# Rebalancing weight splits and the early expert steps: attention-phase chunk spacing, a later w_ple_gate load and split, and a PSUM copy-out moved between engines

A Trainium2 kernel in raw Bass, reviewed for correctness before it was run.

## The reference

~~~python
import math
import jax, jax.numpy as jnp
from jax import lax
import numpy as np
D_MODEL = 1024
BATCH = 1
SEQ = 512
DEPTH = 1
DEC_BATCH = 1
DEC_SEQ = 1024
PAST_LEN = 128
HEAD_DIM = 64
H_A = 8
KV_A = 2
G_A = H_A // KV_A
H_B = 8
KV_B = 2
G_B = H_B // KV_B
D_A = H_A * HEAD_DIM
D_B = H_B * HEAD_DIM
D_MIX = D_A + D_B
IN_COLS = (H_A + 2 * KV_A + H_B + 2 * KV_B) * HEAD_DIM
WINDOW = 128
BLOCK = 128
KSPAN = BLOCK + 2 * WINDOW
NUM_BUCKETS = 32
MAX_DISTANCE = 128
GRID_W = 64
ROPE_THETA = 10000.0
AX_PAIRS = HEAD_DIM // 4
N_EXPERTS = 16
CAPACITY_FACTOR = 2
D_EXPERT = 512
D_PLE = 256
EPS = 1e-6
NEG = -1e30
kernel_name = "hymba_hybrid_encoder_ec_moe"
def rmsnorm(x, g):
    xf = x.astype(jnp.float32)
    r = lax.rsqrt(jnp.mean(xf * xf, axis=-1, keepdims=True) + EPS)
    return (xf * r).astype(x.dtype) * g
def t5_bucket(rel):
    nb = NUM_BUCKETS // 2
    ret = jnp.where(rel > 0, nb, 0)
    n = jnp.abs(rel)
    max_exact = nb // 2
    large = max_exact + (jnp.log(jnp.maximum(n, 1).astype(jnp.float32) / max_exact)
                         / math.log(MAX_DISTANCE / max_exact) * (nb - max_exact)).astype(jnp.int32)
    large = jnp.minimum(large, nb - 1)
    return ret + jnp.where(n < max_exact, n, large)
def window_sink_attention(q, k, v, sink, rel_bias):
    B, T, _ = q.shape
    q = q.reshape(B, T, KV_A, G_A, HEAD_DIM)
    k = k.reshape(B, T, KV_A, HEAD_DIM)
    v = v.reshape(B, T, KV_A, HEAD_DIM)
    pad = ((0, 0), (WINDOW, WINDOW), (0, 0), (0, 0))
    kp = jnp.pad(k, pad)
    vp = jnp.pad(v, pad)
    nb = T // BLOCK
    scale = HEAD_DIM ** -0.5
    qi = jnp.arange(BLOCK)[:, None]
    kj = jnp.arange(KSPAN)[None, :]
    rel = kj - WINDOW - qi
    band = jnp.abs(rel) <= WINDOW
    bias = rel_bias.astype(jnp.float32)[t5_bucket(rel)]
    bias = bias.transpose(2, 0, 1).reshape(KV_A, G_A, BLOCK, KSPAN)
    sink_f = sink.astype(jnp.float32).reshape(KV_A, G_A)[None, :, :, None, None]
    def one_block(i):
        start = i * BLOCK
        qb = lax.dynamic_slice_in_dim(q, start, BLOCK, axis=1)
        kb = lax.dynamic_slice_in_dim(kp, start, KSPAN, axis=1)
        vb = lax.dynamic_slice_in_dim(vp, start, KSPAN, axis=1)
        s = jnp.einsum('bqhgd,bkhd->bhgqk', qb, kb,
                       preferred_element_type=jnp.float32) * scale + bias
        kpos = start - WINDOW + jnp.arange(KSPAN)
        valid = band & ((kpos >= 0) & (kpos < T))[None, :]
        s = jnp.where(valid, s, NEG)
        m = jnp.maximum(jnp.max(s, axis=-1, keepdims=True), sink_f)
        e = jnp.exp(s - m)
        p = e / (jnp.sum(e, axis=-1, keepdims=True) + jnp.exp(sink_f - m))
        return jnp.einsum('bhgqk,bkhd->bqhgd', p.astype(vb.dtype), vb)
    o = lax.map(one_block, jnp.arange(nb))
    return o.transpose(1, 0, 2, 3, 4, 5).reshape(B, T, D_A)
def axial_rope_tables(T):
    rows = T // GRID_W
    row = jnp.repeat(jnp.arange(rows), GRID_W).astype(jnp.float32)
    col = jnp.tile(jnp.arange(GRID_W), rows).astype(jnp.float32)
    freqs = ROPE_THETA ** (-jnp.arange(AX_PAIRS, dtype=jnp.float32) / AX_PAIRS)
    ang = jnp.concatenate([row[:, None] * freqs, col[:, None] * freqs], axis=-1)
    return jnp.cos(ang), jnp.sin(ang)
def apply_rope(x, cos, sin):
    B, T, H, _ = x.shape
    xr = x.astype(jnp.float32).reshape(B, T, H, HEAD_DIM // 2, 2)
    x0, x1 = xr[..., 0], xr[..., 1]
    c = cos[None, :, None, :]
    s = sin[None, :, None, :]
    out = jnp.stack([x0 * c - x1 * s, x0 * s + x1 * c], axis=-1)
    return out.reshape(B, T, H, HEAD_DIM).astype(x.dtype)
def axial_qknorm_attention(q, k, v, gq, gk):
    B, T, _ = q.shape
    q = rmsnorm(q.reshape(B, T, H_B, HEAD_DIM), gq)
    k = rmsnorm(k.reshape(B, T, KV_B, HEAD_DIM), gk)
    v = v.reshape(B, T, KV_B, HEAD_DIM)
    cos, sin = axial_rope_tables(T)
    q = apply_rope(q, cos, sin).reshape(B, T, KV_B, G_B, HEAD_DIM)
    k = apply_rope(k, cos, sin)
    scale = HEAD_DIM ** -0.5
    nb = T // BLOCK
    def one_block(i):
        qb = lax.dynamic_slice_in_dim(q, i * BLOCK, BLOCK, axis=1)
        s = jnp.einsum('bqhgd,bkhd->bhgqk', qb, k,
                       preferred_element_type=jnp.float32) * scale
        p = jax.nn.softmax(s, axis=-1)
        return jnp.einsum('bhgqk,bkhd->bqhgd', p.astype(v.dtype), v)
    o = lax.map(one_block, jnp.arange(nb))
    return o.transpose(1, 0, 2, 3, 4, 5).reshape(B, T, D_B)
def expert_choice_moe(h, w_router, w_gate, w_up, w_down):
    B, T, D = h.shape
    N = B * T
    cap = CAPACITY_FACTOR * N // N_EXPERTS
    hf = h.reshape(N, D)
    logits = jnp.einsum('nd,de->ne', hf, w_router, preferred_element_type=jnp.float32)
    aff = jax.nn.softmax(logits, axis=-1)
    gates, idx = lax.top_k(aff.T, cap)
    xe = hf[idx]
    a = jnp.einsum('ecd,edf->ecf', xe, w_gate)
    u = jnp.einsum('ecd,edf->ecf', xe, w_up)
    ye = jnp.einsum('ecf,efd->ecd', jax.nn.silu(a) * u, w_down)
    ye = gates[..., None].astype(ye.dtype) * ye
    out = jnp.zeros_like(hf).at[idx].add(ye)
    return out.reshape(B, T, D)
def run_trunk(x, p, g_attn, w_in, sink_a, rel_bias, gq_b, gk_b, g_out_a, g_out_b, w_out,
              g_ffn, w_router, w_gate, w_up, w_down, g_ple, w_ple_gate, w_ple_proj, g_final):
    splits = np.cumsum([D_A, KV_A * HEAD_DIM, KV_A * HEAD_DIM, D_B, KV_B * HEAD_DIM])
    for i in range(DEPTH):
        h = rmsnorm(x, g_attn[i])
        proj = h @ w_in[i]
        qa, ka, va, qb, kb, vb = jnp.split(proj, splits, axis=-1)
        oa = window_sink_attention(qa, ka, va, sink_a[i], rel_bias)
        ob = axial_qknorm_attention(qb, kb, vb, gq_b[i], gk_b[i])
        mixed = jnp.concatenate([rmsnorm(oa, g_out_a[i]), rmsnorm(ob, g_out_b[i])], axis=-1)
        x = x + mixed @ w_out[i]
        x = x + expert_choice_moe(rmsnorm(x, g_ffn[i]), w_router[i], w_gate[i], w_up[i], w_down[i])
        gate = jax.nn.sigmoid(rmsnorm(x, g_ple[i]) @ w_ple_gate[i])
        x = x + gate * (p[i] @ w_ple_proj[i])
    return rmsnorm(x, g_final)
def setup_inputs(seed: int = 0) -> dict:
    key = jax.random.key(seed)
    ks = jax.random.split(key, 24)
    f = jnp.float32
    def nrm(k, shape, scale):
        return jax.random.normal(k, shape, f) * scale
    def gain(k, shape):
        return 1.0 + 0.02 * jax.random.normal(k, shape, f)
    return {
        "x_prompt": nrm(ks[0], (BATCH, SEQ, D_MODEL), 1.0),
        "x_sample": nrm(ks[1], (DEC_BATCH, DEC_SEQ, D_MODEL), 1.0),
        "p_prompt": nrm(ks[2], (DEPTH, BATCH, SEQ, D_PLE), 1.0),
        "p_sample": nrm(ks[3], (DEPTH, DEC_BATCH, DEC_SEQ, D_PLE), 1.0),
        "g_attn": gain(ks[4], (DEPTH, D_MODEL)),
        "w_in": nrm(ks[5], (DEPTH, D_MODEL, IN_COLS), D_MODEL ** -0.5),
        "sink_a": nrm(ks[6], (DEPTH, H_A), 0.5),
        "rel_bias": nrm(ks[7], (NUM_BUCKETS, H_A), 0.5),
        "gq_b": gain(ks[8], (DEPTH, HEAD_DIM)),
        "gk_b": gain(ks[9], (DEPTH, HEAD_DIM)),
        "g_out_a": gain(ks[10], (DEPTH, D_A)),
        "g_out_b": gain(ks[11], (DEPTH, D_B)),
        "w_out": nrm(ks[12], (DEPTH, D_MIX, D_MODEL), D_MIX ** -0.5),
        "g_ffn": gain(ks[13], (DEPTH, D_MODEL)),
        "w_router": nrm(ks[14], (DEPTH, D_MODEL, N_EXPERTS), D_MODEL ** -0.5),
        "w_gate": nrm(ks[15], (DEPTH, N_EXPERTS, D_MODEL, D_EXPERT), D_MODEL ** -0.5),
        "w_up": nrm(ks[16], (DEPTH, N_EXPERTS, D_MODEL, D_EXPERT), D_MODEL ** -0.5),
        "w_down": nrm(ks[17], (DEPTH, N_EXPERTS, D_EXPERT, D_MODEL), D_EXPERT ** -0.5),
        "g_ple": gain(ks[18], (DEPTH, D_MODEL)),
        "w_ple_gate": nrm(ks[19], (DEPTH, D_MODEL, D_MODEL), D_MODEL ** -0.5),
        "w_ple_proj": nrm(ks[20], (DEPTH, D_PLE, D_MODEL), D_PLE ** -0.5),
        "g_final": gain(ks[21], (D_MODEL,)),
    }
def reference(x_prompt, x_sample, p_prompt, p_sample, g_attn, w_in, sink_a, rel_bias, gq_b, gk_b,
              g_out_a, g_out_b, w_out, g_ffn, w_router, w_gate, w_up, w_down, g_ple, w_ple_gate,
              w_ple_proj, g_final):
    y_prompt = run_trunk(x_prompt, p_prompt, g_attn, w_in, sink_a, rel_bias, gq_b, gk_b, g_out_a,
                         g_out_b, w_out, g_ffn, w_router, w_gate, w_up, w_down, g_ple, w_ple_gate,
                         w_ple_proj, g_final)
    y_sample = run_trunk(x_sample, p_sample, g_attn, w_in, sink_a, rel_bias, gq_b, gk_b, g_out_a,
                         g_out_b, w_out, g_ffn, w_router, w_gate, w_up, w_down, g_ple, w_ple_gate,
                         w_ple_proj, g_final)
    return (y_prompt, y_sample)
_drawn_inputs = setup_inputs
def setup_inputs(seed=0):
    import zlib
    import numpy as np
    out = dict(_drawn_inputs(seed))
    spreads = {}
    factors = {'sink_a': 8.0,
     'gq_b': 4.538,
     'gk_b': 4.208,
     'g_out_a': 4.457,
     'g_out_b': 4.335,
     'g_ffn': 4.518,
     'g_ple': 8.0,
     'g_final': 2.746}
    for name, (base, spread) in spreads.items():
        noise = np.random.default_rng([zlib.crc32(name.encode()), seed]).standard_normal(out[name].shape)
        drawn = base * np.exp(spread * noise) if base else spread * noise
        out[name] = __import__('jax').numpy.asarray(drawn.astype(out[name].dtype))
    for name, factor in factors.items():
        out[name] = (out[name] * factor).astype(out[name].dtype)
    return out
~~~

## The kernel before

This version passed the check below.

Parts that the change does not touch are left out, as marked.

~~~python
from contextlib import ExitStack
import numpy as np
import concourse.bass as bass
from concourse import mybir
F32 = mybir.dt.float32
F32R = mybir.dt.float32r
U32 = mybir.dt.uint32
ALU = mybir.AluOpType
ACT = mybir.ActivationFunctionType
AX = mybir.AxisListType
P = 128
T_SAMPLE, T_PROMPT = 1024, 512
TOKENS = T_SAMPLE + T_PROMPT
TILES = TOKENS // P
SAMPLE_TILES = T_SAMPLE // P
D = 1024
KC = D // P
HD = 64
HEADS = 8
KV = 2
GROUP = HEADS // KV
QKV = 2 * (HEADS + 2 * KV) * HD
QK_B = (HEADS + KV) * HD
BANK = 512
SCALE = HD ** -0.5
BUCKETS = 32
SPAN = 3 * P
REL = 4 * P
NEG = -1e30
EXPERTS = 16
D_EXPERT = 512
D_PLE = 256
PROMPT_ROW = 32
EPS = 1e-6
GRID_W = 64
ROPE_THETA = 10000.0
class Arena:
# ... lines 38 to 42 left out
    def sb(self, name, shape, dt=F32):
        return self.ctx.enter_context(self.nc.sbuf_tensor(f"{self.stage}_{name}", shape, dt))
# ... lines 45 to 49 left out
    def ps(self, name, shape, dt=F32):
        return self.ctx.enter_context(self.nc.psum_tensor(f"{self.stage}_{name}", shape, dt))
    def sem(self, name):
        self.held.append(self.nc.alloc_semaphore(f"{self.stage}_{name}"))
# ... lines 54 to 76 left out
class Weights:
    def __init__(self, a, name, chunks, cols, ring, hi=None, lo=None, raw=None):
        self.chunks, self.cols, self.ring = chunks, cols, ring
        self.raw = a.sb(f"{name}_raw", [P, ring, cols]) if raw is None else raw
# ... lines 81 to 90 left out
    def high(self, act, k):
        act.wait_ge(self.landed[k % self.ring], 16 * (k // self.ring + 1))
        act.activation(self.hi[:, k, :], self.raw[:, k % self.ring, :], ACT.Copy).then_inc(self.hi_made, 1)
    def low(self, dve, k, ago=None):
        dve.wait_ge(self.hi_made, (k if ago is None else ago) + 1)
        dve.tensor_tensor(self.lo[:, k, :], self.raw[:, k % self.ring, :], self.hi[:, k, :].bitcast(F32),
                          ALU.subtract).then_inc(self.lo_made, 1)
FC = D_EXPERT // P
UNIT = FC * BANK
RAW = 6
# ... lines 101 to 131 left out
def project_inputs(nc, kept, unit, x, xT, w_in, g_attn, gqk, rope, rel_bias, hot, outside, qT_d, kT_d, v_d, rel_rows_d, rel_d, ahead):
    RING = 4
    FEED = 3
    ROUNDS = 5
    with ExitStack() as ctx:
# ... lines 137 to 188 left out
        A_SQ, A_V, A_KA_HI, A_Q_HI, A_QB_HI, A_KB_HI, A_STEPS = 1, 2, 3, 4, 5, 6, 6
        V_SUM, V_NORM, V_GAIN, V_COS, V_SINE, V_SINO, V_ROT, V_KA_LO, V_QA_LO, V_QB_LO, V_KB_LO, V_STEPS = (
# ... lines 191 to 310 left out
        def _(act):
            def high(t, s):
                act.wait_ge(xT_landed[s], (t - s) * 8 + 16)
                if not isinstance(t, int) or t >= 2:
                    act.wait_ge(mm_done, (t - 1) * 3)
                act.activation(h_hi[:, s, :, :], xT_sb[:, s], ACT.Copy).then_inc(h_hi_made, 1)
            def square(t, s):
                act.wait_ge(x_landed[s], (t - s) * 8 + 16)
# ... lines 319 to 323 left out
            def high_w(k):
                act.wait_ge(w_landed[k % RING], 16 * (k // RING + 1))
                act.activation(w_hi[:, k, :], w_raw[:, k % RING, :], ACT.Copy, scale=g_col[:, k:k + 1]).then_inc(w_hi_made, 1)
            def high_first_w():
                act.wait_ge(w_landed[0], 16)
                for c in range(QKV // BANK):
                    cols = slice(c * BANK, (c + 1) * BANK)
                    act.activation(w_hi[:, 0, cols], w_raw[:, 0, cols], ACT.Copy, scale=g_col[:, 0:1]).then_inc(
                        w_hi_made if c == QKV // BANK - 1 else block_hi_made, 1)
            def post_middle(t, s):
# ... lines 334 to 336 left out
                if not isinstance(t, int) or t >= 2:
                    act.wait_ge(v_stored[s], (t - s) * 8)
                act.activation(v_sb[:, s, :], vba(s), ACT.Copy, scale=rinv[:, s, 0:1]).then_inc(act_step, 1)
            def post(t, s):
                if not isinstance(t, int) or t >= 1:
# ... lines 342 to 349 left out
                act.activation(q_hl[:, HEADS:, 0, :], qg[:, 0:BANK].rearrange("p (h d) -> p h d", d=HD),
                               ACT.Copy).then_inc(act_step, 1)
                act.activation(k_hl[:, KV:, 0, :], qg[:, BANK:].rearrange("p (h d) -> p h d", d=HD),
                               ACT.Copy).then_inc(act_step, 1)
            def copy_out(t, s):
                for r in range(ROUNDS):
# ... lines 356 to 360 left out
                    out = qT[:, 4 * r:4 * r + 4, :] if r < 4 else kT[:]
                    act.activation(out, p_qk[:, (s + r) % 2, :, :], ACT.Copy).then_inc(qk_copied, 1)
            high(0, 0)
            act.wait_ge(g_landed, 16)
# ... lines 365 to 478 left out
        def _(pe):
            PASSES = ((h_hi, w_hi), (h_hi, w_lo), (h_lo, w_hi))
            def chunk(s, c, first, last, after=None):
                cols = slice(c * BANK, (c + 1) * BANK)
                for k in range(first, last):
# ... lines 484 to 552 left out
class AttentionAhead:
# ... lines 554 to 576 left out
    def reserve(self, ctx):
        ctx.enter_context(self.nc.sbuf_tensor("ahead", [P, (self.nc.sbuf_top - self.low) // 4], F32, side="right"))
# ... lines 579 to 633 left out
def attend(nc, kept, unit, qT_d, kT_d, v_d, ahead, mixed_d, w_next, out_w, ring, ring_low, following):
    with ExitStack() as ctx:
# ... lines 636 to 644 left out
        T, N, FIRST_PROMPT = T_SAMPLE, TILES, SAMPLE_TILES
# ... lines 646 to 682 left out
        t_done = sem("t_done")
        t_out = sems("t_out", 2)
        sp_turn, dve_turn = sem("sp_turn"), sem("dve_turn")
        A, B = 0, 1
        pv_done = [sem(f"pv_done{g}") for g in "ab"]
        oT_out = [sem(f"oT_out{g}") for g in "ab"]
        o_turned = [sem(f"o_turned{g}") for g in "ab"]
        o_made = [sem(f"o_made{g}") for g in "ab"]
        o_squared = [sem(f"o_squared{g}") for g in "ab"]
        meaned = [sem(f"meaned{g}") for g in "ab"]
        rooted = [sem(f"rooted{g}") for g in "ab"]
        mixed_made = [sem(f"mixed_made{g}") for g in "ab"]
        stored = ahead.stored
        z_made, e_made, den_made, share_made = sem("z_made"), sem("e_made"), sem("den_made"), sems("share_made", 2)
        w = Weights(a, "w_out", KC, D, KC, *out_parts(out_w), out_parts(ring)[1])
        a.begin()
        block = ctx.enter_context(nc.Block())
        VALUES_B_STEPS = (3, 4, 5, 6, 7, HEADS + 1)
        LATE_STEPS = range(2, 7)
        def copy_late(eng, bank, copy, i, j):
            if is_start(i) and j in LATE_STEPS and (j - LATE_STEPS[0]) % 2 == bank:
                r = j - LATE_STEPS[0]
                eng.wait_ge(late_turned, r + 1)
                copy(late_qT[:, 4 * r:4 * r + 4, :] if r < 4 else late_kT[:], (p_o, p_ot)[bank][:]).then_inc(late_copied[bank], 1)
        SPLIT_ORDER = (5, 6, 7, 0, 1, 2, 3, 4)
        next_mT = p_s[:, 0, :].rearrange("p (k q) -> p k q", k=KC)
        def split_next(part, i, j):
            for tile, first, chunks in ((FIRST_PROMPT - 1, 4, (5, 6, 7)), (FIRST_PROMPT, 4, (0, 1, 2, 3)), (FIRST_PROMPT + 1, 4, (4,))):
                if isinstance(i, int) and i == tile and first <= j < first + len(chunks):
                    part(chunks[j - first], SPLIT_ORDER.index(chunks[j - first]))
        def edges(first, last):
            return (1 if first else 0), (2 if last else 3)
        def is_start(i):
            return isinstance(i, int) and i == 0
        def turned_at(j):
            return (0, j - 2) if j >= 2 else (-1, 14 + j)
        def ahead_of(part, first):
            return sample if first else part
        def run(engine, tile):
            with engine.Fori(0, (SAMPLE_TILES - 2) // 2) as m:
                tile(sample, m * 2 + 1, 1, False, False)
                tile(sample, m * 2 + 2, 0, False, False)
            tile(sample, SAMPLE_TILES - 1, 1, False, True)
            for i in range(FIRST_PROMPT, N):
                tile(prompt, i, i % 2, i == FIRST_PROMPT, i == N - 1)
        @block.sync
        def _(sp):
            def load(i, s, first, last):
                lo, hi = edges(first, last)
                row = i * P if isinstance(i, int) else sp.snap(i * P)
                left = (i - 1) * P if isinstance(i, int) else sp.snap(i * P - P)
                src = lambda at, size: slice(at, at + size) if isinstance(i, int) else bass.ds(at, size)
                if not isinstance(i, int) or i >= 2:
                    sp.wait_ge(qk_done, i * 16 - 16)
                    sp.wait_ge(pv_done[A], i - 1)
                    sp.sem_inc(sp_turn, 1)
                sp.dma_start(q_sb[s][:].bitcast(F32).rearrange("p h q -> p (h q)"), qT_d[src(row, P), :]).then_inc(
# ... lines 740 to 812 left out
        def _(pe):
# ... lines 814 to 842 left out
            def turn(part, i, head, first, last):
                pe.wait_ge(exp_done, i * 16 + head + 1)
                lo, hi = edges(first, last) if head < HEADS else (0, 4)
                for r in range(part.rounds(head)):
                    n = part.round_of(head, r)
                    if not (is_start(i) and n < 2):
                        pe.wait_ge(t_out[n % 2], part.half(i) + n // 2)
                    for b in range(lo, hi):
                        at = (4 * r + b) * P
                        last_mm = pe.transpose(p_t[:, n % 2, b, :].bitcast(F32R), probs_r[:, head % 4, at:at + P], ident_r[:])
                    last_mm.then_inc(t_done, 1)
            def values(v_all, g, blocks, begin, end):
                for b in blocks:
# ... lines 856 to 866 left out
            def values_b(part, i, j):
                if j == 3:
                    for b in range(2):
                        pe.wait_ge(t_out[b], part.half(i + 1))
                    pe.wait_ge(oT_out[A], i + 1)
                at = VALUES_B_STEPS.index(j)
# ... lines 873 to 878 left out
            def turn_late(r):
# ... lines 880 to 884 left out
                mm.then_inc(late_turned, 1)
            def tile(part, i, s, first, last):
                start = is_start(i)
                for j in range(2 * HEADS):
# ... lines 889 to 900 left out
                    if HEADS + 3 <= j < HEADS + 6:
# ... lines 902 to 904 left out
                        if j == HEADS + 3:
                            for b in range(2):
                                pe.wait_ge(t_out[b], part.half(i) + HEADS // 2)
                            if not start:
                                pe.wait_ge(oT_out[B], i)
# ... lines 910 to 946 left out
        def copy_turned(eng, bank, part, i, head, first, last, copy):
            kv, g = head % HEADS // GROUP, head % GROUP
            for r in range(part.rounds(head)):
                n = part.round_of(head, r)
                if n % 2 != bank:
                    continue
                eng.wait_ge(t_done, part.ago(i) + n + 1)
                if head < HEADS:
                    lo, hi = edges(first, last)
                    if head < 2 and not is_start(i):
                        eng.wait_ge(pv_done[A], i)
                    copy(pT_a[:, lo:hi, kv, g, :], p_t[:, bank, lo:hi, :]).then_inc(t_out[bank], 1)
                else:
                    if head < HEADS + 2 and not is_start(i):
                        eng.wait_ge(pv_done[B], i)
                    copy(pT_b[:, 4 * r:4 * r + 4, kv, g, :], p_t[:, bank, :, :]).then_inc(t_out[bank], 1)
        def copy_of_step(eng, bank, part, i, j, first, last, copy):
            back, head = turned_at(j)
# ... lines 965 to 973 left out
        def _(act):
            def copy(out, in_):
                return act.activation(out, in_, ACT.Copy)
            def exponentials(part, i, s, head, first, last):
                lo, hi = edges(first, last)
                act.wait_ge(ntop_done, i * 16 + head + 1)
                if head >= 4:
                    act.wait_ge(t_done, part.ago(i) + part.round_of(head - 4) + part.rounds(head - 4))
                elif not is_start(i):
                    old = ahead_of(part, first)
                    act.wait_ge(t_done, old.ago(i) - (old.per_tile - old.round_of(head + 12) - old.rounds(head + 12)))
                if head < HEADS:
                    src, dst = s_a[:, head % 2, lo * P:hi * P], probs[:, head % 4, lo * P:hi * P]
# ... lines 987 to 994 left out
            def out_of_psum(i, g, fresh):
# ... lines 996 to 998 left out
                copy(oT[g][:], p_o[:]).then_inc(oT_out[g], 1)
            def tile(part, i, s, first, last):
                start = is_start(i)
                for j in range(2 * HEADS):
# ... lines 1003 to 1019 left out
            def high_next(t):
                act.wait_ge(next_turned, t + 1)
                if t == 0:
                    act.wait_ge(w.lo_made, KC)
                act.activation(following.m_hi[:, t, :, :], next_mT, ACT.Copy).then_inc(next_hi, 1)
            for head in (14, 15):
                copy_turned(act, 0, prompt, N - 1, head, False, False, copy)
# ... lines 1027 to 1032 left out
        def _(dve):
# ... lines 1034 to 1071 left out
            def share_b(i, s):
                dve.wait_ge(exp_done, i * 16 + 16)
                dve.reciprocal(share[B][:], total[:, s, HEADS:]).then_inc(share_made[B], 1)
            def tile(part, i, s, first, last):
                start = is_start(i)
                for j in range(2 * HEADS):
# ... lines 1078 to 1162 left out
class ExpertsStart:
    SPLIT = 3
    def __init__(self, nc, kept, ctx, ring, raw_landed, expert_rows, ident_r, late, inputs_low):
        a = Arena(nc, ctx, "edge", kept)
        low = nc.sbuf_base
        S = 2 * T_SAMPLE // EXPERTS
# ... lines 1169 to 1178 left out
    def high(self, act, n):
        act.wait_ge(self.raw_landed[n], 16)
        act.activation(self.w_hi[:, n], self.raw[:, n], ACT.Copy).then_inc(self.hi_made, 1)
    def low_part(self, dve, n):
        dve.wait_ge(self.hi_made, n + 1)
        dve.tensor_tensor(self.w_lo[:, n], self.raw[:, n], self.w_hi[:, n].bitcast(F32), ALU.subtract).then_inc(
            self.lo_made, 1)
    def turn_x(self, pe):
        pe.wait_ge(self.rows.xs_landed, 16)
        for r in range(2):
            for b in range(4):
                k = 4 * r + b
                mm = pe.transpose(self.p_t[:, r, b * self.S:(b + 1) * self.S].bitcast(F32R),
                                  self.rows.rows_r[:, 0, k * P:(k + 1) * P], self.ident_r[:])
            mm.then_inc(self.t_done, 1)
    def x_high(self, act):
        for r in range(2):
            act.wait_ge(self.t_done, r + 1)
            act.activation(self.xT_hi[:, 4 * r:4 * r + 4, :], self.p_t[:, r, :].rearrange("p (k c) -> p k c", c=self.S),
                           ACT.Copy).then_inc(self.x_hi_made, 1)
    def x_low(self, dve):
        for r in range(2):
            dve.wait_ge(self.x_hi_made, r + 1)
            dve.tensor_tensor(self.xT_lo[:, 4 * r:4 * r + 4, :], self.p_t[:, r, :].rearrange("p (k c) -> p k c", c=self.S),
                              self.xT_hi[:, 4 * r:4 * r + 4, :].bitcast(F32), ALU.subtract).then_inc(self.t_out, 1)
def mix_and_route(nc, kept, open_block, start, unit, inputs, out_w, ring, g_ffn, w_router, pT, w_pp, acc_d, h_d, ple_d, gates, slots,
                  experts_w, raw_landed, expert_rows, stored, ple_stored):
    CAP, HALF = 2 * T_SAMPLE // EXPERTS, 2 * T_PROMPT // EXPERTS
    LIST_ROWS = 3 * 32 + EXPERTS
    S_HALF, P_HALF = T_SAMPLE // 2, T_PROMPT // 2
    AHEAD = 4
    PC = D_PLE // P
    with ExitStack() as ctx:
# ... lines 1212 to 1257 left out
        N = TILES
        def run(engine, step, last):
            for t in range(1, 4):
                step(t, t % 2)
# ... lines 1262 to 1272 left out
        SEARCHES = ((0, EXPERTS, S_HALF, CAP), (32, EXPERTS, S_HALF, CAP), (64, 32 + EXPERTS, P_HALF, HALF))
        ROUNDS = [size // 8 for _, _, _, size in SEARCHES]
        OPS = [3 * n - 1 for n in ROUNDS]
# ... lines 1276 to 1366 left out
        def _(act):
            def high(t, s):
                act.wait_ge(mT_made, t + 1)
                if later(t, 2):
                    act.wait_ge(mm_done, (t - 1) * 2)
                act.activation(m_hi[:, s, :, :], p_mT[:], ACT.Copy).then_inc(m_hi_made, 1)
            def square(t, s):
                act.wait_ge(x1_made, t + 1)
# ... lines 1375 to 1378 left out
            def copy_hT(t):
                act.wait_ge(hT_made, t + 1)
                if later(t, 1):
                    act.wait_ge(logits_made, t)
                act.activation(hT[:], p_hT[:], ACT.Copy).then_inc(hT_out, 1)
            def softmax(t):
                act.wait_ge(ntop_made, t + 1)
# ... lines 1386 to 1396 left out
            def split_p(t):
                if t == 0:
                    act.wait_ge(p_landed, 16)
                if t >= AHEAD:
                    act.wait_ge(ple_done, t - AHEAD + 1)
                act.activation(pT_hi[:, t % AHEAD], pT_sb[:, t], ACT.Copy).then_inc(pT_hi_made, 1)
            def out_p(t):
                s = ple_slot(t)
                act.wait_ge(ple_done, t + 1)
                if t >= AHEAD:
                    act.wait_ge(ple_stored[t % AHEAD], t // AHEAD * 16)
                act.activation(ple[:, t % AHEAD, :], p_big[:, s, :], ACT.Copy).then_inc(ple_out, 1)
                if t + AHEAD < N:
                    split_p(t + AHEAD)
# ... lines 1411 to 1693 left out
class TailInputs:
    X = 4
# ... lines 1696 to 1709 left out
def experts(nc, kept, block, start, unit, h_d, acc_d, w_gate, w_up, w_down, gates, slots, ring, raw_landed, expert_rows, w_pg, pg_hi, pg_lo, pg_raw,
            g_ple, following, ple_stored):
    S, R = 2 * T_SAMPLE // EXPERTS, 2 * T_PROMPT // EXPERTS
    E = EXPERTS
    SPLIT, PER = start.SPLIT, 6
    UNITS = PER * E
    X_ROUNDS, H_ROUNDS = 3, 2
    ROUNDS = X_ROUNDS + H_ROUNDS
    with ExitStack() as ctx:
# ... lines 1719 to 1744 left out
        a.join()
        def is_int(e):
            return isinstance(e, int)
        def first_unit(e):
            return 0 if is_int(e) and e == 0 else e * PER - 2
        def first_pair(e):
            return 0 if is_int(e) and e == 0 else e * (PER // 2) - 1
        def units(e):
            if is_int(e) and e == 0:
                return [(j, j, j) for j in range(4)]
            if is_int(e) and e == E:
                return [(4, UNITS - 2, 4), (5, UNITS - 1, 5)]
            return [(j, e * PER - 2 + j, 4 + j) for j in range(PER)]
        def inside(e):
            return not is_int(e) or 0 <= e < E
        def later(e, n):
            return not is_int(e) or e >= n
        def x_round(e):
            return 0 if is_int(e) and e == 0 else e * ROUNDS - H_ROUNDS
        def h_round(e):
            return (E - 1) * ROUNDS + X_ROUNDS if is_int(e) and e == E - 1 else e * ROUNDS + 2 * X_ROUNDS
        def down_done(e):
            return UNITS - 1 if is_int(e) and e == E - 1 else e * PER + PER + 3
        def is_last(e):
            return is_int(e) and e == E - 1
        def hidden_parts(e):
            return (last_hT_hi, last_hT_lo) if is_last(e) else (hT_hi, hT_lo)
        PG_OF = {2: range(0, 5), E - 1: range(5, KC)}
        def scatter_at(e, half):
            return 4 * (E - 2) + 4 * half + 2 * (e - E + 2) + 2 if e >= E - 2 else 4 * e + 2 * half + 2
        def over_steps(engine, step):
            for e in (0, 1, 2):
                step(e)
            with engine.Fori(3, E - 1) as e:
                step(e)
        @block.sync
        def _(sp):
            def step(e):
                for j, n, at in units(e):
                    if is_int(n) and n < RAW:
                        continue
                    src = expert_unit(w_gate, w_up, w_down, e if is_int(e) else sp.snap(e), j)
                    sp.wait_ge(pair_done, (n - RAW) // 2 + 1 if is_int(n) else
                               first_pair(e) + j // 2 - RAW // 2 + 1)
                    sp.sem_inc(sp_turn, 1)
                    sp.dma_start(raw[:, at % RAW], src).then_inc(raw_landed[at % RAW], 16)
            following.load_gain(sp, g_ple)
            for e in (0, 1):
                step(e)
            sp.wait_ge(start.ple_out, TILES)
            sp.wait_ge(t_out, 2)
            for done in ple_stored:
                sp.wait_ge(done, 16 * TILES // len(ple_stored))
            for half in range(2):
                sp.dma_start(pg_raw[:, 4 * half:4 * half + 4, :],
                             w_pg.rearrange("(k p) c -> p k c", p=P)[:, 4 * half:4 * half + 4, :]).then_inc(pg_landed, 16)
            with sp.Fori(2, E) as e:
                step(e)
            step(E)
            sp.wait_ge(pair_done, 3 * E - 2)
            sp.wait_ge(ys_added, 16 * E)
            following.load_first(sp, acc_d)
            sp.wait_ge(following.x_landed[0], 16)
            for t in range(1, following.X):
                following.load(sp, acc_d, t)
        @block.gpsimd
        def _(pool):
            def gather(e):
                pool.wait_ge(t_done, x_round(e - 1) + X_ROUNDS)
                expert_rows.gather_sample(pool, e)
                expert_rows.gather_prompt(pool, e)
            def scatter(e, half):
                y, added, rows, col = ((ys, ys_added, S, e), (yr, yr_added, R, PROMPT_ROW + e))[half]
                if e == E - 1:
                    y = (last_ys, last_yr)[half]
                pool.wait_ge(weighed, scatter_at(e, half))
                if e:
                    pool.wait_ge(added, 16 * e)
                pool.indirect_dma_start(out=acc_d, out_offset=bass.IndirectOffsetOnAxis(
                    ap=slots[0:rows, col:col + 1], axis=0), in_=y, in_offset=None,
                    compute_op=ALU.add).then_inc(added, 16)
            for e in range(1, 3):
                gather(e)
            for e in range(E - 2):
# ... lines 1829 to 1843 left out
        def _(act):
            def split_pg(k):
                act.wait_ge(pg_landed, 32)
                act.wait_ge(following.g_landed, 16)
                act.activation(pg_hi[:, k, :], pg_raw[:, k, :], ACT.Copy, scale=following.g[:, k:k + 1]).then_inc(
                    pg_hi_made, 1)
            def split(e, t):
# ... lines 1851 to 1853 left out
                act.wait_ge(raw_landed[at % RAW], landed_count(e, t) * 16)
                if later(n, SPLIT):
                    act.wait_ge(unit_done, n - (SPLIT - 1))
                act.activation(w_hi[:, at % SPLIT], raw[:, at % RAW], ACT.Copy).then_inc(hi_made, 1)
            def x_high(e):
                for r in range(2):
                    act.wait_ge(t_done, x_round(e) + r + 1)
                    act.activation(xT_hi[:, 4 * r:4 * r + 4, :], p_t[:, r, :].rearrange("p (k c) -> p k c", c=S),
                                   ACT.Copy).then_inc(x_hi_made, 1)
            def silu_sample(e):
                act.wait_ge(unit_done, first_unit(e) + 3)
                if later(e, 1):
                    act.wait_ge(mul_made, e * 2 - 1)
                act.activation(silu_s[:], p_g[:], ACT.Silu).then_inc(silu_made, 1)
            def silu_prompt(e):
                act.wait_ge(pair_done, first_pair(e) + 2)
                if later(e, 1):
                    act.wait_ge(mul_made, e * 2)
                act.activation(silu_r[R:2 * R, :], p_gu[0:R, :], ACT.Silu).then_inc(silu_made, 1)
            def hidden_high(e):
                act.wait_ge(t_done, h_round(e) + 1)
                act.activation(hidden_parts(e)[0][:], p_t[:, 1, :].rearrange("p (f c) -> p f c", c=S), ACT.Copy).then_inc(
                    h_hi_made, 1)
            def hidden_prompt(e):
                act.wait_ge(t_done, h_round(e) + 2)
                act.activation(xT_r[:, 0:FC, :], p_t[:, 0, 0:FC * R].rearrange("p (f c) -> p f c", c=R), ACT.Copy).then_inc(
                    t_out, 1)
            def step(e):
                split(e, 3)
                if is_int(e) and e == 0:
                    act.activation(called[:], ident[:, 0:1], ACT.Silu)
                split(e, 4)
                for k in PG_OF.get(e, ()) if is_int(e) else ():
                    split_pg(k)
                split(e, 5)
                silu_sample(e)
                if is_int(e) and e == 0:
                    x_high(1)
                split(e, 6)
                if is_last(e):
                    split(e, 7)
                    hidden_high(e)
                    silu_prompt(e)
                    hidden_prompt(e)
                    return
                silu_prompt(e)
                if not is_int(e) or e:
                    x_high(e + 1)
                if inside(e - 1):
                    split(e, 7)
                    split(e, 8)
                hidden_high(e)
            split(0, 2)
            over_steps(act, step)
            step(E - 1)
        @block.vector
        def _(dve):
            def split_pg(k):
                dve.wait_ge(pg_hi_made, k + 1)
                dve.scalar_tensor_tensor(out=pg_lo[:, k, :], in0=pg_raw[:, k, :], scalar=following.g[:, k:k + 1],
                                         in1=pg_hi[:, k, :].bitcast(F32), op0=ALU.mult, op1=ALU.subtract).then_inc(
                                             pg_lo_made, 1)
            def split(e, t):
                n, at = to_split(e, t)
                if at is None:
                    return
                dve.wait_ge(hi_made, n + 1)
                dve.tensor_tensor(w_lo[:, at % SPLIT], raw[:, at % RAW], w_hi[:, at % SPLIT].bitcast(F32),
                                  ALU.subtract).then_inc(lo_made, 1)
            def x_low(e):
                for r in range(2):
                    dve.wait_ge(x_hi_made, e * 2 + r + 1)
                    dve.tensor_tensor(xT_lo[:, 4 * r:4 * r + 4, :], p_t[:, r, :].rearrange("p (k c) -> p k c", c=S),
                                      xT_hi[:, 4 * r:4 * r + 4, :].bitcast(F32), ALU.subtract).then_inc(t_out, 1)
            def x_prompt(e):
                dve.wait_ge(t_done, x_round(e) + X_ROUNDS)
                dve.tensor_copy(xT_r[:], p_t[:, 0, :].rearrange("p (k c) -> p k c", c=R)).then_inc(t_out, 1)
            def multiply_sample(e):
                dve.wait_ge(silu_made, e * 2 + 1)
# ... lines 1933 to 1937 left out
            def hidden_low_sample(e):
                hi, lo = hidden_parts(e)
                dve.wait_ge(h_hi_made, e + 1)
                dve.tensor_tensor(lo[:], p_t[:, 1, :].rearrange("p (f c) -> p f c", c=S), hi[:].bitcast(F32),
                                  ALU.subtract).then_inc(t_out, 1)
            def hidden_prompt(e):
                dve.wait_ge(t_done, h_round(e) + 2)
                dve.tensor_copy(hT_r[:], p_t[:, 0, 0:FC * R].rearrange("p (f c) -> p f c", c=R)).then_inc(t_out, 1)
            def weigh(e, q):
                if q < 2:
                    dve.wait_ge(unit_done, down_done(e) + q)
                    y, added, rows, src, col = ys, ys_added, slice(0, S), p_y[:, q, :], 0
                else:
                    dve.wait_ge(pair_done, e * 3 + 5 if not is_int(e) or e < E - 1 else UNITS // 2)
                    y, added, rows, col = yr, yr_added, slice((q - 2) * R, (q - 1) * R), PROMPT_ROW
                    src = (p_gu if is_last(e) else p_yr)[rows, :]
                if is_last(e):
                    y = last_ys if q < 2 else last_yr
                elif q % 2 == 0 and later(e, 1):
                    dve.wait_ge(added, e * 16)
                gate = gates[rows, col + e:col + e + 1] if is_int(e) else gates[rows, bass.ds(e + col, 1)]
                dve.tensor_scalar(y[:, q % 2 * BANK:(q % 2 + 1) * BANK], src, gate, None, ALU.mult).then_inc(weighed, 1)
            def step(e):
                split(e, 3)
                split(e, 4)
                for k in PG_OF.get(e, ()) if is_int(e) else ():
                    split_pg(k)
                split(e, 5)
                multiply_sample(e)
                if is_int(e) and e == 0:
                    x_low(1)
                    multiply_prompt(0)
                    x_prompt(1)
                    hidden_low_sample(0)
                    hidden_prompt(0)
                    split(0, 6)
                    return
                split(e, 6)
                multiply_prompt(e)
                x_low(e + 1)
                if inside(e - 1):
                    split(e, 7)
                    weigh(e - 1, 0)
                    x_prompt(e + 1)
                    split(e, 8)
                    weigh(e - 1, 1)
                    weigh(e - 1, 2)
                    weigh(e - 1, 3)
                hidden_low_sample(e)
                hidden_prompt(e)
            def last_step():
                e = E - 1
                split(e, 3)
                split(e, 4)
                for k in PG_OF[e]:
                    split_pg(k)
                split(e, 5)
                multiply_sample(e)
                split(e, 6)
                weigh(e - 1, 0)
# ... lines 1998 to 2013 left out
        def _(pe):
            def turn_x(e):
                pe.wait_ge(xs_landed, e * 16 + 16)
                if later(e, 1):
                    pe.wait_ge(t_out, x_round(e))
                pe.sem_inc(pe_turn, 1)
                for r in range(2):
                    for b in range(4):
                        k = 4 * r + b
                        mm = pe.transpose(p_t[:, r, b * S:(b + 1) * S].bitcast(F32R), xs_r[:, k * P:(k + 1) * P], ident_r[:])
                    mm.then_inc(t_done, 1)
            def turn_x_prompt(e):
                pe.wait_ge(xr_landed, e * 16 + 16)
                pe.wait_ge(t_out, x_round(e) + 1)
                pe.sem_inc(pe_turn, 1)
                for k in range(KC):
                    mm = pe.transpose(p_t[:, 0, k * R:(k + 1) * R].bitcast(F32R), xr_r[:, k * P:(k + 1) * P],
                                      ident_r[0:R, 0:R])
                mm.then_inc(t_done, 1)
            def turn_hidden_sample(e):
                pe.wait_ge(mul_made, e * 2 + 1)
                pe.wait_ge(t_out, h_round(e) - 1)
                pe.sem_inc(pe_turn, 1)
                for f in range(FC):
                    mm = pe.transpose(p_t[:, 1, f * S:(f + 1) * S].bitcast(F32R), hid_s_r[:, f * P:(f + 1) * P],
                                      ident_r[:])
                mm.then_inc(t_done, 1)
            def turn_hidden_prompt(e):
                pe.wait_ge(mul_made, e * 2 + 2)
                pe.wait_ge(t_out, h_round(e))
                pe.sem_inc(pe_turn, 1)
                for f in range(FC):
                    mm = pe.transpose(p_t[:, 0, f * R:(f + 1) * R].bitcast(F32R), hid_r_r[:, f * P:(f + 1) * P],
                                      ident_r[0:R, 0:R])
                mm.then_inc(t_done, 1)
            def sample(out, at, x_hi, x_lo, k0, start, stop, between=None):
                for k in range(FC):
# ... lines 2051 to 2065 left out
            def gate_up(e, half):
                if half == 0:
                    pe.wait_ge(t_out, x_round(e) + X_ROUNDS - 1)
                for j, n, at in units(e)[2 * half:2 * half + 2]:
                    pe.wait_ge(lo_made, n + 1)
# ... lines 2071 to 2075 left out
            def gate_up_prompt(e, half):
                at = units(e)[2 * half][2]
                if half == 0:
                    pe.wait_ge(t_out, x_round(e) + X_ROUNDS)
                if is_int(e) and e == 0 and half == 0:
                    pe.wait_ge(start.ple_out, TILES)
# ... lines 2082 to 2084 left out
            def down(e, j):
                pe.wait_ge(t_out, h_round(e) + (1 if is_last(e) else H_ROUNDS))
                _, n, at = units(e + 1)[j - 6]
                pe.wait_ge(lo_made, n + 1)
# ... lines 2089 to 2091 left out
            def down_prompt(e):
                at = units(e + 1)[-2][2]
                if is_last(e):
                    pe.wait_ge(t_out, h_round(e) + H_ROUNDS)
                    pe.wait_ge(mul_made, e * 2 + 2)
                    prompt(p_gu, at, xT_r, 0, True, True)
# ... lines 2098 to 2135 left out
def embed_out(nc, kept, block, start, unit, acc_d, ple_d, w_hi, w_lo, inputs, g_final, y):
    X = inputs.X
    with ExitStack() as ctx:
# ... lines 2139 to 2152 left out
        IN, OUT = 0, 1
# ... lines 2154 to 2164 left out
        N = TILES
# ... lines 2166 to 2223 left out
        def _(act):
# ... lines 2225 to 2234 left out
            def high(t):
# ... lines 2236 to 2238 left out
                for n, k in enumerate(parts(t)):
                    if t == 0 and n == 0:
                        act.wait_ge(first_turned, 1)
                    else:
                        act.wait_ge(T_made, t + 1)
                    act.activation(h_hi[:, s, k, :], p_T[:, k, :], ACT.Copy).then_inc(hi_made, 1)
            def sigmoid(t):
                act.wait_ge(mm_done, 2 * t + 2)
# ... lines 2247 to 2401 left out
def encoder_layer(nc, i, y):
    def scratch(name, shape):
        return nc.dram_tensor(name, shape, F32).ap()
# ... lines 2405 to 2468 left out
def kernel(**inputs):
# ... lines 2470 to 2499 left out
    args = {n: nc.dram_tensor(f"in_{n}", v.shape, mybir.dt.from_np(v.dtype), kind="ExternalInput").ap()
            for n, v in arrays.items()}
    y = nc.dram_tensor("out_y", (TOKENS, D), F32, kind="ExternalOutput").ap()
# ... lines 2503 to 2506 left out
~~~

## The change

The change evens out work between the Scalar and Vector engines at two points. The out-projection weight splits during attention are spread over every second step of the first prompt tile. In the expert phase the w_ple_gate load and its first five splits move one expert later, with one more step unrolled. The copy of the second expert's prompt rows out of PSUM moves from the Vector engine to the Scalar engine, so that step 0 of the Vector engine is shorter.

~~~diff
--- before.py
+++ after.py
@@ -706,11 +706,13 @@
                 copy(late_qT[:, 4 * r:4 * r + 4, :] if r < 4 else late_kT[:], (p_o, p_ot)[bank][:]).then_inc(late_copied[bank], 1)
         SPLIT_ORDER = (5, 6, 7, 0, 1, 2, 3, 4)
         next_mT = p_s[:, 0, :].rearrange("p (k q) -> p k q", k=KC)
         def split_next(part, i, j):
-            for tile, first, chunks in ((FIRST_PROMPT - 1, 4, (5, 6, 7)), (FIRST_PROMPT, 4, (0, 1, 2, 3)), (FIRST_PROMPT + 1, 4, (4,))):
-                if isinstance(i, int) and i == tile and first <= j < first + len(chunks):
-                    part(chunks[j - first], SPLIT_ORDER.index(chunks[j - first]))
+            for tile, steps, chunks in ((FIRST_PROMPT - 1, (4, 5, 6), (5, 6, 7)), (FIRST_PROMPT, (4, 6, 8, 10), (0, 1, 2, 3)),
+                                        (FIRST_PROMPT + 1, (4,), (4,))):
+                if isinstance(i, int) and i == tile and j in steps:
+                    chunk = chunks[steps.index(j)]
+                    part(chunk, SPLIT_ORDER.index(chunk))
         def edges(first, last):
             return (1 if first else 0), (2 if last else 3)
         def is_start(i):
             return isinstance(i, int) and i == 0
@@ -1768,15 +1770,15 @@
         def is_last(e):
             return is_int(e) and e == E - 1
         def hidden_parts(e):
             return (last_hT_hi, last_hT_lo) if is_last(e) else (hT_hi, hT_lo)
-        PG_OF = {2: range(0, 5), E - 1: range(5, KC)}
+        PG_OF = {3: range(0, 5), E - 1: range(5, KC)}
         def scatter_at(e, half):
             return 4 * (E - 2) + 4 * half + 2 * (e - E + 2) + 2 if e >= E - 2 else 4 * e + 2 * half + 2
         def over_steps(engine, step):
-            for e in (0, 1, 2):
+            for e in range(4):
                 step(e)
-            with engine.Fori(3, E - 1) as e:
+            with engine.Fori(4, E - 1) as e:
                 step(e)
         @block.sync
         def _(sp):
             def step(e):
@@ -1788,18 +1790,18 @@
                                first_pair(e) + j // 2 - RAW // 2 + 1)
                     sp.sem_inc(sp_turn, 1)
                     sp.dma_start(raw[:, at % RAW], src).then_inc(raw_landed[at % RAW], 16)
             following.load_gain(sp, g_ple)
-            for e in (0, 1):
+            for e in range(3):
                 step(e)
             sp.wait_ge(start.ple_out, TILES)
             sp.wait_ge(t_out, 2)
             for done in ple_stored:
                 sp.wait_ge(done, 16 * TILES // len(ple_stored))
             for half in range(2):
                 sp.dma_start(pg_raw[:, 4 * half:4 * half + 4, :],
                              w_pg.rearrange("(k p) c -> p k c", p=P)[:, 4 * half:4 * half + 4, :]).then_inc(pg_landed, 16)
-            with sp.Fori(2, E) as e:
+            with sp.Fori(3, E) as e:
                 step(e)
             step(E)
             sp.wait_ge(pair_done, 3 * E - 2)
             sp.wait_ge(ys_added, 16 * E)
@@ -1877,8 +1879,11 @@
             def hidden_prompt(e):
                 act.wait_ge(t_done, h_round(e) + 2)
                 act.activation(xT_r[:, 0:FC, :], p_t[:, 0, 0:FC * R].rearrange("p (f c) -> p f c", c=R), ACT.Copy).then_inc(
                     t_out, 1)
+            def x_prompt_second():
+                act.wait_ge(t_done, x_round(1) + X_ROUNDS)
+                act.activation(xT_r[:], p_t[:, 0, :].rearrange("p (k c) -> p k c", c=R), ACT.Copy).then_inc(t_out, 1)
             def step(e):
                 split(e, 3)
                 if is_int(e) and e == 0:
                     act.activation(called[:], ident[:, 0:1], ACT.Silu)
@@ -1896,9 +1901,11 @@
                     silu_prompt(e)
                     hidden_prompt(e)
                     return
                 silu_prompt(e)
-                if not is_int(e) or e:
+                if is_int(e) and e == 0:
+                    x_prompt_second()
+                else:
                     x_high(e + 1)
                 if inside(e - 1):
                     split(e, 7)
                     split(e, 8)
@@ -1966,9 +1973,8 @@
                 multiply_sample(e)
                 if is_int(e) and e == 0:
                     x_low(1)
                     multiply_prompt(0)
-                    x_prompt(1)
                     hidden_low_sample(0)
                     hidden_prompt(0)
                     split(0, 6)
                     return
~~~

## The check

The check is the build for the chip, then a run in the instruction-level simulator with its race detector on. The run must end, and the outputs must be finite and agree with the reference within bounds. The ways it can end:

A. it passes
B. a data race: two accesses to the same memory (SBUF, PSUM or DRAM) that nothing orders, a PSUM bank conflict among them
C. a semaphore race: a wait that different increments can meet, or an increment or clear that is not ordered with a wait and can change what the wait sees
D. deadlock or hang: instructions wait on each other for ever, whether the build finds the cycle, the simulator stops, or the run times out
E. NaN or inf turns up in an output or on the way
F. wrong values: finite, but they differ from the reference by more than the check allows
G. a read of memory that was never written or still holds another tile's data, or an access out of bounds
H. the build refuses the kernel: no space, an operand or instruction that the hardware rules do not allow, or a check of the builder such as low-precision accumulation
I. the chip stops the program with an error

## The review, before the run

**Copy-out of the second expert's prompt rows (highest risk).** `t_out` counts copy-outs of `p_t` by number, so its thresholds assume an order of increments. With `X_ROUNDS = 3` and `H_ROUNDS = 2`, `x_round(1) = 3` and `h_round(0) = 6`.
- Rounds 3 and 4 are `x_low(1)`, r = 0 and r = 1, on the Vector engine. They read `p_t[:, 0]` and `p_t[:, 1]`.
- Round 5 is the prompt copy from `p_t[:, 0]`.
- Rounds 6 and 7 are the hidden copies of expert 0.

Before the change, rounds 3 to 7 all came from the Vector queue in that order. Now round 5 comes from ACT in `x_prompt_second`.

Its only new wait is `act.wait_ge(t_done, x_round(1) + X_ROUNDS)`, which is `t_done >= 6`. That sixth increment comes from `turn_x_prompt(1)`, which waits for `t_out >= x_round(1) + 1 = 4`. So round 3 is ordered before ACT's copy, but round 4 is not.

The earlier ACT waits do not close this:
- `silu_prompt(0)` waits for `pair_done >= 2`, which is PE work on expert 0.
- `split(0, 6)` waits for a raw load and `unit_done`.
- `x_high(1)` runs ahead of `x_low(1)`, so it orders ACT before the Vector engine and not after it.

`turn_hidden_sample(0)` then waits for `t_out >= h_round(0) - 1 = 5` and overwrites `p_t[:, 1]`. The meaning of 5 is that rounds 0 to 4 are out. The value can now also be reached with rounds 0 to 3 plus ACT's round 5, while `x_low(1)` r = 1 still reads `p_t[:, 1]`.

Its other wait, `mul_made >= 1`, is met by `multiply_sample(0)`, which the Vector engine issues before `x_low(1)`. `gate_up(1, 0)` also waits for 5.

Timing would normally put r = 1 first, so values would likely be right. The order is still not enforced. A PE wait in the lines left out, ahead of `turn_x_prompt(1)`, could close it, but nothing shown does.

The last expert already has ACT increment `t_out`. There `turn_hidden_prompt` also waits for `mul_made >= 32`, which orders the pair if the unseen `last_step` issues `hidden_low_sample` before `multiply_prompt`. Step 0 has no such link.

**Other `t_out` waits near it.**
- `turn_hidden_prompt(0)` waits for 6. Round 6 needs `h_hi_made`, which ACT makes after `x_prompt_second`, so 6 implies rounds 0 to 5. Safe.
- `turn_x(2)` waits for 8, the full count. Totals are unchanged. Safe.

**Buffers of the moved copy.** `xT_r` is written after PE has passed `gate_up_prompt(0, 1)`, provided PE order is as before. The next write, `x_prompt(2)`, follows `gate_up_prompt(1, 0)`, which needs 6. ACT reads one bank of `p_t` and the Vector engine the other, so there is no bank conflict. The ACT write into `xT_r` has the form that `hidden_prompt` already uses.

**w_ple_gate.** The load now follows `step(2)` on sync. Its last weight wait is `pair_done >= 5`, reached in PE's step 1, so there is no cycle with the split in step 3. Both engines take the same `PG_OF` table. k = 0..4, then 5..7, keeps the `pg_hi_made` order. Splitting later is safe against the final consumer.

**Unrolling.** `range(4)` plus `Fori(4, E - 1)` covers 0 to 14. Sync does 0 to 2, then 3 to 15, then `E`. For e = 2, the integer threshold `(n - RAW) // 2 + 1` gives 3, 4, 5, equal to the symbolic form. Slots `(4 + j) % 6` agree with `n % 6`.

**Attention splits.** Steps (4, 6, 8, 10) keep chunk order 0, 1, 2, 3, so `SPLIT_ORDER.index` still matches `hi_made`. The final `lo_made` count stays 8. A cycle at steps 8 or 10 would need different ACT and Vector interleaving there, and those lines are left out.

**Numerics.** A copy changes engine; the arithmetic is the same.

**Least trusted place:** the wait `t_out >= 5` in `turn_hidden_sample(0)`, now fed by two unordered engines.

Chances: A 22, B 10, C 61, D 3, E 0.5, F 1.5, G 1, H 0.5, I 0.5.
Forecast: C.

## The result

The version failed with a semaphore race.

~~~text
SemaphoreRace: Activation (I-7656) increments semaphore 136:kept_t_out from 5 to 6 and is not ordered after PE (I-8278)'s wait for it >= 5, which can be met by DVE (I-7891) (incremented it to 5) and also by this update: on hardware the wait may pass after either.
~~~

## The repair

A later version passed the same check. Against the failing version:

~~~diff
--- before.py
+++ after.py
@@ -1874,21 +1874,18 @@
                 act.activation(silu_r[R:2 * R, :], p_gu[0:R, :], ACT.Silu).then_inc(silu_made, 1)
             def hidden_high(e):
                 act.wait_ge(t_done, h_round(e) + 1)
                 act.activation(hidden_parts(e)[0][:], p_t[:, 1, :].rearrange("p (f c) -> p f c", c=S), ACT.Copy).then_inc(
                     h_hi_made, 1)
             def hidden_prompt(e):
                 act.wait_ge(t_done, h_round(e) + 2)
                 act.activation(xT_r[:, 0:FC, :], p_t[:, 0, 0:FC * R].rearrange("p (f c) -> p f c", c=R), ACT.Copy).then_inc(
                     t_out, 1)
-            def x_prompt_second():
-                act.wait_ge(t_done, x_round(1) + X_ROUNDS)
-                act.activation(xT_r[:], p_t[:, 0, :].rearrange("p (k c) -> p k c", c=R), ACT.Copy).then_inc(t_out, 1)
             def step(e):
                 split(e, 3)
                 if is_int(e) and e == 0:
                     act.activation(called[:], ident[:, 0:1], ACT.Silu)
                 split(e, 4)
                 for k in PG_OF.get(e, ()) if is_int(e) else ():
                     split_pg(k)
                 split(e, 5)
                 silu_sample(e)
@@ -1896,21 +1893,19 @@
                     x_high(1)
                 split(e, 6)
                 if is_last(e):
                     split(e, 7)
                     hidden_high(e)
                     silu_prompt(e)
                     hidden_prompt(e)
                     return
                 silu_prompt(e)
-                if is_int(e) and e == 0:
-                    x_prompt_second()
-                else:
+                if not is_int(e) or e:
                     x_high(e + 1)
                 if inside(e - 1):
                     split(e, 7)
                     split(e, 8)
                 hidden_high(e)
             split(0, 2)
             over_steps(act, step)
             step(E - 1)
         @block.vector
@@ -1968,18 +1963,19 @@
                 split(e, 3)
                 split(e, 4)
                 for k in PG_OF.get(e, ()) if is_int(e) else ():
                     split_pg(k)
                 split(e, 5)
                 multiply_sample(e)
                 if is_int(e) and e == 0:
                     x_low(1)
                     multiply_prompt(0)
+                    x_prompt(1)
                     hidden_low_sample(0)
                     hidden_prompt(0)
                     split(0, 6)
                     return
                 split(e, 6)
                 multiply_prompt(e)
                 x_low(e + 1)
                 if inside(e - 1):
                     split(e, 7)
~~~

## Which parts matter

Each of these was run through the same check:

- only the part of the repair at lines 1905 to 1907 (from `if is_int(e) and e == 0:`) of the failing version: deadlocked ("DeadlockException: Deadlock detected! / simulate(): machine quiescent with 19 timeline(s) still parked — deadlock: /   core 0 I-7287: parked on SemWait { wait: SyncWait { sync_type: semaphore, id: 164, ant_name: Some("moe_pair_done"), wait_mode: sem_ge_imm, wait_value: Some(5), wait_reg: None }, receive_overhead_ns: 0 }")
- only the part of the repair at lines 1977 to 1977 (from `hidden_low_sample(0)`) of the failing version: failed with a semaphore race, as before
- the repair without its part at lines 1883 to 1885 (from `def x_prompt_second():`) of the failing version: passed the check
- the repair without its part at lines 1977 to 1977 (from `hidden_low_sample(0)`) of the failing version: deadlocked ("DeadlockException: Deadlock detected! / simulate(): machine quiescent with 19 timeline(s) still parked — deadlock: /   core 0 I-7287: parked on SemWait { wait: SyncWait { sync_type: semaphore, id: 164, ant_name: Some("moe_pair_done"), wait_mode: sem_ge_imm, wait_value: Some(5), wait_reg: None }, receive_overhead_ns: 0 }")

## Why

**The fault.** `t_out` numbers the copy-outs of `p_t`, so each wait on it assumes a fixed order of increments. The lines that break the order are the new `x_prompt_second()`, its call in ACT's step 0, and the removal of `x_prompt(1)` from the Vector engine's step 0.

With `x_round(1) = 3` and `h_round(0) = 6`, the count runs as follows:
- Expert 0's three copy-outs bring it to 3.
- `x_low(1)` on the Vector engine brings it to 4 (r = 0) and 5 (r = 1).
- Expert 1's prompt copy brings it to 6.
- `hidden_low_sample(0)` and `hidden_prompt(0)` bring it to 7 and 8.

The change moved the third of these steps to ACT. Its wait is `act.wait_ge(t_done, x_round(1) + X_ROUNDS)`, that is `t_done >= 6`. PE's sixth increment comes from `turn_x_prompt(1)`, whose wait on `t_out` is for 4. That orders `x_low(1)` r = 0 before the ACT copy, but not r = 1.

The Vector engine's r = 1 and the ACT copy are therefore unordered, and either may take the count from 4 to 5. Two of the PE waits shown ask for 5: `turn_hidden_sample(0)` (`h_round(e) - 1`) and `gate_up(1, 0)` (`x_round(e) + X_ROUNDS - 1`). Both mean that r = 1 is out.

In the simulated order the Vector engine made 5 and ACT made 6. The message says that ACT's update could equally have met the wait. That update must be `x_prompt_second`: ACT's only other shown increment of `t_out` is in the last expert's `hidden_prompt`, at a far higher count. Which of the two PE waits is I-8278 is not settled.

**The repair.** Two hunks act together: ACT's step 0 loses the call, and the Vector engine's step 0 regains `x_prompt(1)`. Increments 4, 5 and 6 then come from one in-order queue, with `x_low(1)` before `x_prompt(1)`, so 5 again means that r = 1 is done. This cures the missing order and does not merely silence the check.

The runs bear this out:
- Restoring only `x_prompt(1)` leaves the ACT increment in place, and the semaphore race remains.
- Removing only the call deadlocks, and so does the repair without the `x_prompt(1)` line.
- Keeping the unused definition of `x_prompt_second` passes, so deleting it is tidying.

**The deadlock of the half repairs.** No engine makes the prompt copy-out. In code order, the last `t_out` increment of the Vector engine's step 0 is in `hidden_prompt(0)`, which now leaves `t_out` at 7. Its next increment is `x_low(2)` in step 1.

On PE, `turn_x(2)` waits for `x_round(2) = 8` and `down(0, ·)` waits for `h_round(0) + H_ROUNDS = 8`. `x_low(2)` needs ACT's `x_high(2)`, which needs `turn_x(2)`. So PE waits for the Vector engine, which waits through ACT for PE.

The fifth `pair_done` belongs to units 8 and 9, expert 0's down projection. It never comes, which fits the parked wait for `moe_pair_done` at 5. The message does not name that waiter's engine.

**Not involved.** The spacing of the attention splits, `PG_OF`, the longer unrolling and the later `w_pg` load all stay in the version that passed. That version shows them sound under this check.

**Untested alternative.** Keeping the copy on ACT with `act.wait_ge(t_out, 5)` before it would order it after r = 1 (not run).

## On a chip

It could do harm: if ACT's copy made the count 5 first, PE could overwrite `p_t[:, 1]` in `turn_hidden_sample(0)` while the Vector engine still reads it. The Trainium skill's page "PSUM — Partial Sum Buffer" says that such an overlap on one bank and quadrant raises an error and mostly gives the reader wrong data. The window should be narrow, because `x_low(1)` r = 1 is next on its queue and ACT has already issued its input; no chip run is shown.

## The review in hindsight

The review forecast C and named the fault. The step that decided it was following ACT's new wait back through PE: `t_done >= 6` comes from `turn_x_prompt(1)`, whose own wait is 4, "So round 3 is ordered before ACT's copy, but round 4 is not." It then looked for thresholds that rely on round 4 and found both candidates, `turn_hidden_sample(0)` and `gate_up(1, 0)`. The tool's message has the same value, 5, and the same two engines.

It also checked whether ACT's earlier waits close the gap, and noticed that `x_high(1)` orders ACT before the Vector engine and not after it.

One place could be tied down further. The reuse of `xT_r` was called safe "provided PE order is as before", but `silu_prompt(0)` on the same queue waits for `pair_done >= 2`, both of expert 0's gate/up pairs, just ahead of the copy. If `gate_up_prompt` raises `pair_done` (those lines are left out), that wait closes the question directly. It does not affect the forecast.

## What to carry to other kernels

When one step of a counted sequence moves to another engine, list every wait on that semaphore and ask whether the moved increment can stand in for an earlier one. A threshold identifies particular work only if no increment outside that work can be counted towards it. Trace the moved step's own wait back to its producer and see which lower count that producer required; a correct total proves nothing about order. When such a move is undone, restore the old increment and remove the new one together, since here one half alone raced and the other deadlocked.
